# A change to a kernel

A Trainium2 kernel in raw Bass. Each change is traced through the code before it is run; then its result is given, and at the end why.

## The inputs

From the reference program:

~~~python
D_MODEL = 1024
BATCH = 1
SEQ = 128
DEPTH = 1
DEC_BATCH = 1
DEC_SEQ = 1024
PAST_LEN = 256
GRID_W = 64
CONV_W = D_MODEL // 2
DN_HEADS = 4
DK = 128
DV = 128
QK_W = DN_HEADS * DK
V_W = DN_HEADS * DV
D_MIX = CONV_W + V_W
D_FF = ((8 * D_MODEL // 3 + 127) // 128) * 128
CHUNK = 64
EPS = 1e-6
IN_COLS = 3 * CONV_W + 2 * QK_W + 2 * V_W + 4 * DN_HEADS
kernel_name = "hybrid_conv_gdn_diffusion_step"
_drawn_inputs = setup_inputs
def setup_inputs(seed: int = 0) -> dict:
    key = jax.random.key(seed)
    ks = jax.random.split(key, 24)
    nrm = lambda k, shape, s: jax.random.normal(k, shape, jnp.float32) * s
    dt = jnp.exp(jax.random.uniform(ks[10], (DEPTH, 2, DN_HEADS), jnp.float32,
                                    np.log(1e-3), np.log(1e-1)))
    return {
        "x_prompt": nrm(ks[0], (BATCH, SEQ, D_MODEL), 1.0),
        "x_sample": nrm(ks[1], (DEC_BATCH, DEC_SEQ, D_MODEL), 1.0),
        "state_deltanet": nrm(ks[2], (DEC_BATCH, DEPTH, 2, DN_HEADS, DK, DV), 0.3),
        "c": nrm(ks[3], (DEC_BATCH, D_MODEL), 1.0),
        "c_ctx": nrm(ks[4], (D_MODEL,), 1.0),
        "w_ada": nrm(ks[5], (DEPTH, D_MODEL, 6 * D_MODEL), 0.5 * D_MODEL ** -0.5),
        "b_ada": nrm(ks[6], (DEPTH, 6 * D_MODEL), 0.02),
        "norm1_w": 1.0 + nrm(ks[7], (DEPTH, D_MODEL), 0.02),
        "w_in": nrm(ks[8], (DEPTH, D_MODEL, IN_COLS), D_MODEL ** -0.5),
        "conv_a_w": nrm(ks[9], (DEPTH, 3, CONV_W), 0.5),
        "qkv_conv_w": nrm(ks[11], (DEPTH, 3, 2 * QK_W + V_W), 0.5),
        "a_log": jnp.log(jax.random.uniform(ks[12], (DEPTH, 2, DN_HEADS), jnp.float32, 1.0, 16.0)),
        "dt_bias": dt + jnp.log(-jnp.expm1(-dt)),
        "o_norm_w": 1.0 + nrm(ks[13], (DEPTH, DV), 0.02),
        "w_out": nrm(ks[14], (DEPTH, D_MIX, D_MODEL), D_MIX ** -0.5),
        "norm2_w": 1.0 + nrm(ks[15], (DEPTH, D_MODEL), 0.02),
        "w_up": nrm(ks[16], (DEPTH, D_MODEL, 2 * D_FF), D_MODEL ** -0.5),
        "ffn_conv_w": nrm(ks[17], (DEPTH, 3, 3, D_FF), 1.0 / 3.0),
        "w_down": nrm(ks[18], (DEPTH, D_FF, D_MODEL), D_FF ** -0.5),
        "final_norm_w": 1.0 + nrm(ks[19], (D_MODEL,), 0.02),
    }
def setup_inputs(seed=0):
    import zlib
    import numpy as np
    out = dict(_drawn_inputs(seed))
    spreads = {}
    factors = {'state_deltanet': 2.838, 'o_norm_w': 22.394, 'norm2_w': 8.0, 'final_norm_w': 8.153}
    for name, (base, spread) in spreads.items():
        noise = np.random.default_rng([zlib.crc32(name.encode()), seed]).standard_normal(out[name].shape)
        drawn = base * np.exp(spread * noise) if base else spread * noise
        out[name] = __import__('jax').numpy.asarray(drawn.astype(out[name].dtype))
    for name, factor in factors.items():
        out[name] = (out[name] * factor).astype(out[name].dtype)
    return out
~~~

## The kernel

This version passes the check below. Parts that the changes do not touch are left out, as marked.

~~~python
import numpy as np
import concourse.bass as bass
from concourse import mybir
from concourse.alu_op_type import AluOpType as ALU
F32 = mybir.dt.float32
F32R = mybir.dt.float32r
I32 = mybir.dt.int32
ACT = mybir.ActivationFunctionType
P = 128
D = 1024
KT = D // P
LAT, CTX = 1024, 128
T = LAT + CTX
TW = 384
NT = T // TW
GRID = 64
ROWS = LAT // GRID
H = 4
TT_ = T // P
# ... lines 20 to 35 left out
N_QKV, N_AB, N_CONV, N_GATE = 12, 1, 12, 4
N_Z = N_QKV + N_AB + N_CONV + N_GATE
N_OUT = 8
GROUPS = 5
# ... lines 40 to 42 left out
U_OUT = N_Z
U_FFN = U_OUT + N_OUT
U_TAIL = U_FFN + 1 + 12 * GROUPS
N_SPLIT = U_TAIL + 5
B_FFN = U_FFN
B_TAIL = B_FFN + 1 + 16 * GROUPS
# ... lines 49 to 68 left out
class Tally:
    def __init__(self, sem):
        self.sem, self.n, self.i, self.per, self.n0 = sem, 0, None, 0, 0
    def inc(self, ins):
        ins.then_inc(self.sem, 1)
        self.n += 1
        return self.n
    def value(self, n=None):
        n = self.n if n is None else n
        return n if self.i is None else self.i * self.per + n
# ... lines 79 to 84 left out
def build(nc, const, preds, xT, s0, wts, y_out, s_out, yc_d, g_d):
# ... lines 86 to 88 left out
    def place(name, shape, dt, off=None):
        n = 4
        for s in shape[1:]:
            n *= s
        if off is None:
            off = at[0]
            at[0] += (n + 31) // 32 * 32
        return nc.alloc_sbuf_tensor_at(name, shape, dt, offset=off)
# ... lines 97 to 103 left out
    onw = place("onw", [P, 1], F32)
# ... lines 105 to 107 left out
    wH = place("wH", [P, 2, D], F32R)
    wL = place("wL", [P, 2, D], F32R)
    R0 = at[0]
    def blk(n):
        return R0 + n * BLK
    assert blk(35) < 229344
    hH = place("hH", [P, KT, T], F32R, blk(0))
    hL = place("hL", [P, KT, T], F32R, blk(8))
    X = place("X", [P, KT, T], F32, blk(16))
    QKV = place("QKV", [P, 12, T], F32, blk(16))
# ... lines 118 to 123 stand in the diff
    ccb = place("ccb", [P, T], F32, blk(31))
# ... lines 125 to 130 stand in the diff
    def tail_place(name, shape, dt=F32):
        n = 4
        for s in shape[1:]:
            n *= s
        o = off[0]
        off[0] += n
        assert off[0] <= 229344, name
        return place(name, shape, dt, o)
# ... lines 139 to 146 left out
    def dplace(name, shape):
# ... lines 148 to 152 left out
            doff[0] += n
            return place(name, shape, F32, o)
        return tail_place(name, shape)
# ... lines 156 to 173 stand in the diff
    G = place("G", [P, GS + ZC], F32, blk(32))
    fa = place("fa", [P, 2, T], F32, blk(32) + ((GS + ZC) * 4 + 31) // 32 * 32)
# ... lines 176 to 181 stand in the diff
    ps = nc.alloc_psum_tensor("ps", [P, 8, 512], F32)
    def mat(name):
        k = C_MAT + MATS.index(name) * P
        return cst[:, k:k + P]
    def pred(level, upper):
        return prd[:, 2 * level + upper, :]
    def bank3(side, n):
# ... lines 189 to 197 stand in the diff
    side_free = [s["side_free0"], s["side_free1"]]
    dot = [0]
    def plain(eng):
# ... lines 201 to 208 left out
    def units(eng, lo, hi, body):
        n = (hi - lo) // 4
        if n > 1:
            with eng.Fori(0, n) as i:
                for u in range(4):
                    body(i * 4 + (lo + u), lo + u, i)
        else:
            n = 0
        for w in range(lo + 4 * n, hi):
            body(w, w, 0)
    def landed(w4, i):
        return (i + (w4 // RAW + 1)) * 16
    ORDER = {
# ... lines 222 to 228 left out
    STEP, N_STEP = {}, {}
    for e, order in ORDER.items():
        for scan in (False, True):
# ... lines 232 to 234 left out
    SEM = {(e, scan): s[("scan_" if scan else "pre_") + e] for e in ORDER for scan in (False, True)
           if N_STEP[e, scan]}
    with nc.Block() as block:
        @block.sync
        def _(sp):
            sp.dma_start(cst[:], const).then_inc(s["cst_in"], 16)
            def load(w, w4, i):
                sp.dma_start(raw[:, w4 % RAW, :], wts[w]).then_inc(raw_in[w4 % RAW], 16)
            for w in range(RAW):
                load(w, w, 0)
            sp.dma_start(X[:, 0:4, :], xT[:, 0:4, :]).then_inc(s["x_in"], 16)
            def after_ada(w, w4, i):
                sp.wait_ge(s["ada_used"], w - RAW + 1)
                load(w, w4, i)
            def after_split(w, w4, i):
                sp.wait_ge(s["wl_ready"], w - RAW - N_ADA + 1)
                load(w, w4, i)
# ... lines 252 to 281 stand in the diff
                    scan = name.isupper()
                    if scan not in parts:
                        continue
                    t = tile if scan else (tile[0], tile[1] + 1)
                    for d in range(2):
                        def after(e, of, dd, back=0):
# ... lines 288 to 290 left out
                            eng.wait_ge(SEM[e, of.isupper()], t[0] * n + ((t[1] - back) * n + STEP[e, of, dd]))
                        stage(name, d, t, after).then_inc(SEM[me, scan], 1)
# ... lines 293 to 318 left out
        def small(k):
            first = ps[:, k, 0:1]
# ... lines 321 to 348 left out
                    return gp.tensor_tensor(b["QD"][:], b["QE"][:], b["qkv"][:, 0:H, :], ALU.mult)
                after("act", "at", d)
                return gp.tensor_tensor(b["AT"][:], b["AT"][:], bh(mat(("OU", "OL")[d])), ALU.mult)
# ... lines 352 to 357 left out
        def delta_act(act):
# ... lines 359 to 362 left out
            def stage(name, d, t, after):
# ... lines 364 to 375 left out
                if name in ("e1", "e2"):
                    r, scale, f = (b["R1"], -1.0, GE) if name == "e1" else (b["R2"], 1.0, NG)
# ... lines 378 to 423 left out
                    return V.tensor_tensor(b["R1"][:], heads(P0), bh(mat(f"E{d}")), ALU.add)
                if name == "g2":
                    after("dve", "pt", d, 1)
                    return V.tensor_tensor(b["R2"][:], heads(P0), bh(mat(f"I{d}")), ALU.add)
# ... lines 428 to 431 left out
                    return V.tensor_tensor(b["A"][:], heads(P1), b["R1"][:], ALU.mult)
# ... lines 433 to 436 left out
                    return V.tensor_tensor(b["PT"][:], heads(P0), b["R2"][:], ALU.mult)
# ... lines 438 to 440 left out
                    return V.tensor_tensor(b["AT32"][:], heads(P1), bh(mat("D32")), ALU.mult)
# ... lines 442 to 446 left out
                    return V.tensor_tensor(b["T"][:], b["X"][:], bh(cst[:, k:k + Q]), ALU.mult)
                if name == "t1":
                    after("dve", "t0", d)
                    return V.tensor_tensor(b["T"][:], b["T"][:], bh(cst[:, C_SUB:C_SUB + Q]), ALU.add)
# ... lines 451 to 465 left out
                    return V.tensor_tensor(blocks(b["TT"][:]), spread(b["Tt"][:]), mask4("D32"), ALU.mult)
# ... lines 467 to 483 left out
                    return V.tensor_tensor(b["TT"][:], b["TT"][:], heads(P1), ALU.add)
# ... lines 485 to 498 left out
                    return V.tensor_tensor(b["vnew"][r], b["U"][r], heads(S1)[r], ALU.subtract)
# ... lines 500 to 520 left out
        def delta_pe(pe):
            M = nc.tensor.matmul
# ... lines 523 to 618 left out
        def _(pool):
            pool.dma_start(X[:, 4:8, :], xT[:, 4:8, :]).then_inc(s["x_in1"], 16)
            pool.dma_start(prd[:], preds).then_inc(s["prd_in"], 16)
            def low(u, u4):
                pool.wait_ge(s["wh_ready"], u + 1)
                nc.gpsimd.tensor_tensor(wL[:, u4 % 2, :], raw[:, u4 % RAW, :],
                                        wH[:, u4 % 2, :].bitcast(F32), ALU.subtract).then_inc(s["wl_ready"], 1)
            low(0, 0)
            low(1, 1)
            units(pool, 2, U_CONV + 2, lambda u, u4, i: low(u, u4))
            for j in range(4):
# ... lines 630 to 637 stand in the diff
                pool.wait_ge(side_free[w % 2], w // 2 + 1)
# ... lines 639 to 648 stand in the diff
                pool.wait_ge(s["pH_ready"], cnt)
                nc.gpsimd.tensor_tensor(pL[:, slot, :], fa[:, f % 2, :], pH[:, slot, :].bitcast(F32),
                                        ALU.subtract).then_inc(s["pL_ready"], 1)
            low(U_FFN + 2, U_FFN + 2)
# ... lines 653 to 666 left out
        def _(act):
# ... lines 668 to 672 left out
            last.then_inc(s["act_step"], 1)
            def ada_rows(m):
# ... lines 675 to 677 left out
                for j in range(2):
                    last = A(modrow[:, m % 2, 512 * j:512 * j + 512], ps[0:2, 4 + 2 * (m % 2) + j, :], ACT.Copy)
# ... lines 680 to 696 stand in the diff
                act.wait_ge(s["act_step"], astep.value())
                A(rs[:], rs[:], ACT.Exp, scale=-0.5).then_inc(s["rstd_ready"], 1)
            def norm_high(k, ubuf, shift):
                act.wait_ge(s["mod_ready"], 2)
                for b in range(KT):
                    act.wait_ge(s["u_ready"], 8 * k + b + 1)
# ... lines 703 to 711 stand in the diff
            def high(u, u4, i, done=None):
                act.wait_ge(raw_in[u4 % RAW], landed(u4 + N_ADA, i))
                A(wH[:, u4 % 2, :], raw[:, u4 % RAW, :], ACT.Copy).then_inc(s["wh_ready"], 1)
            high(0, 0, 0)
# ... lines 716 to 741 left out
            def norm_qk(n):
                act.wait_ge(s["qkv_done"], N_QKV)
                if n:
                    act.wait_ge(s["qm_done"], n)
                A(qn[:], QKV[:, n, :], ACT.Square).then_inc(s["qs_ready"], 1)
                for j in range(NT):
                    act.wait_ge(s["qs_done"], NT * n + (j + 1 if j < 1 else NT))
                    A(qn[:, j * TW:j * TW + TW], ps[:, 6 + (NT * n + j) % 2, 0:TW], ACT.Ln,
                      bias=biases[:, 0:1]).then_inc(s["qs_read"], 1)
                act.wait_ge(s["qs_read"], NT * n + NT)
                A(qn[:], qn[:], ACT.Exp, scale=-0.5, bias=(biases[:, 1:2] if n < H else 0.0)).then_inc(s["qr_ready"], 1)
            b = N_QKV
            act.wait_ge(s["blk_done"], b + 1)
# ... lines 755 to 757 left out
            last.then_inc(side_free[b % 2], 1)
            for j in range(4):
                for k in range(3):
                    b = U_CONV + 3 * j + k
                    act.wait_ge(s["blk_done"], b + 1)
# ... lines 763 to 780 stand in the diff
                    last = A(tb[:, n * TW:n * TW + TW], bank3(b % 2, n), ACT.Tanh, scale=0.5)
                last.then_inc(s["tanh_done"], 1)
            act.wait_ge(s["abt_ready"], 1)
            act.wait_ge(s["tanh_done"], N_QKV + N_GATE)
            act.wait_ge(side_free[(N_Z - 1) % 2], (N_Z - 1) // 2 + 1)
            ab = ps[:, 6, 0:TT_ * 16].rearrange("p (t c) -> p t c", c=16)
            A(gA[:], ab[:, :, 0:8], ACT.Exp, scale=-1.0).then_inc(s["g_act"], 1)
            act.wait_ge(s["g_dve"], 2)
            A(gL[:], gA[:], ACT.Ln)
            A(gC[:], gC[:], ACT.Exp, scale=-1.0).then_inc(s["g_act"], 1)
            act.wait_ge(s["g_act"], 2)
            A(gC[:], gC[:], ACT.Ln, bias=biases[:, 2:3])
            A(cst[:, C_ALOG:C_ALOG + 8], cst[:, C_ALOG:C_ALOG + 8], ACT.Exp).then_inc(s["g_act"], 1)
            act.wait_ge(s["g_pe"], 1)
# ... lines 795 to 799 left out
            act.wait_ge(s["g_dve"], 5)
            A(field(GG), gp(0), ACT.Copy)
            A(field(NG), gp(0), ACT.Copy, scale=-1.0)
            A(v4(gB), gp(0), ACT.Exp)
            A(field(KE), gp(1), ACT.Exp)
# ... lines 805 to 832 stand in the diff
            act.wait_ge(s["ffn_init"], 1)
            def gt_block(f, side):
                if not isinstance(f, int) or f:
                    act.wait_ge(s["fc_done"], f)
                evac_rows(side, gs, gc, 1).then_inc(side_free[side], 1)
            def gelu(f, f4):
                act.wait_ge(s["fc_done"], f + 1)
                A(fa[:, f4 % 2, :], fa[:, f4 % 2, :], ACT.Gelu_apprx_tanh).then_inc(s["gelu_done"], 1)
            def p_high(f, f4, slot, side, nfree):
                act.wait_ge(side_free[side], nfree)
                A(pH[:, slot, :], fa[:, f4 % 2, :], ACT.Copy).then_inc(s["pH_ready"], 1)
# ... lines 844 to 846 left out
            with act.Fori(0, GROUPS) as g:
# ... lines 848 to 856 left out
                for j in range(4):
                    act.wait_ge(s["blk_done"], g * 16 + (b0 + 8 + 2 * j + 2))
                    high(g * 12 + (ub0 + 8 + j + 2), ub0 + 8 + j + 2, g * 3)
            f0 = 4 * GROUPS
            act.wait_ge(s["blk_done"], B_TAIL + 1)
# ... lines 862 to 864 left out
            act.wait_ge(s["blk_done"], B_TAIL + 2)
            high(U_TAIL + 3, U_TAIL + 3, 0)
            p_high(f0, f0, 0, (B_TAIL + 1) % 2, (B_TAIL + 1) // 2 + 1)
            gelu(f0 + 1, f0 + 1)
# ... lines 869 to 875 stand in the diff
            V.memset(biases[:, 0:1], EPS)
            V.memset(biases[:, 1:2], -0.5 * float(np.log(P)))
# ... lines 878 to 880 left out
            V.tensor_scalar(onw[:], cst[:, C_ON:C_ON + 1], 0.5, None, ALU.mult).then_inc(s["oz"], 1)
            dve.wait_ge(s["act_step"], 1)
# ... lines 883 to 899 left out
            def norm_apply(k, scl, ubuf, rs, shift):
                dve.wait_ge(s["rstd_ready"], k + 1)
                def u_of(b):
# ... lines 903 to 907 left out
                    last.then_inc(s["u_ready"], 1)
                u_of(0)
                for b in range(KT):
                    if b + 1 < KT:
                        u_of(b + 1)
                    dve.wait_ge(s["hH_ready"], 8 * k + b + 1)
                    dve.wait_ge(s["u_ready"], 8 * k + b + 1)
                    for which, (lo, hi) in enumerate(((0, LAT), (LAT, T))):
                        last = V.scalar_tensor_tensor(hL[:, b, lo:hi], ubuf[:, b % 2, lo:hi],
# ... lines 917 to 922 stand in the diff
            norm_apply(0, sc1, ub, rstd, 0)
            add_bias(2, 6, 3)
            scale_of(sc2, 4, C_N2)
            dve.wait_ge(s["hL_ready"], 8)
# ... lines 927 to 929 left out
            step = Tally(s["dve_step"])
# ... lines 931 to 942 left out
            def qkv_block(b, b4, chain):
# ... lines 944 to 951 left out
                src = (lambda t: t[:]) if isinstance(b, int) else (lambda t: t[:].unsqueeze(1))
                V.scalar_tensor_tensor(dst, src(tb), 1.0, src(acc), ALU.add, ALU.mult).then_inc(s["qkv_done"], 1)
# ... lines 954 to 961 left out
            def norm_qk(b):
                n = b - B_NORM - 1
                if 0 <= n < 2 * H:
                    dve.wait_ge(s["qr_ready"], n + 1)
                    V.tensor_tensor(QKV[:, n, :], QKV[:, n, :], qn[:], ALU.mult).then_inc(s["qm_done"], 1)
            for j in range(4):
# ... lines 968 to 973 left out
                dve.wait_ge(s["conv_done"], N_QKV + j)
                per = TW // GRID
                for n in range(NT):
                    rows = min(per, ROWS - n * per)
                    V.tensor_tensor(zs[:, n * per:n * per + rows, 1:GRID + 1],
                                    bank3(b % 2, n)[:, 0:rows * GRID].rearrange("p (r c) -> p r c", c=GRID),
                                    ccb[:, n * TW:n * TW + rows * GRID].rearrange("p (r c) -> p r c", c=GRID), ALU.mult)
                V.tensor_tensor(zc[:, 1:CTX + 1], bank3(b % 2, NT - 1)[:, TW - CTX:TW], ccb[:, LAT:T],
                                ALU.mult).then_inc(side_free[b % 2], 1)
                dve.wait_ge(side_free[b % 2], b // 2 + 1)
# ... lines 984 to 991 stand in the diff
                for n in range(NT):
                    last = V.tensor_tensor(ccb[:, n * TW:n * TW + TW], bank3(b % 2, n), acc[:, n * TW:n * TW + TW],
                                           ALU.mult)
                last.then_inc(side_free[b % 2], 1)
                norm_qk(b)
            for g in range(N_GATE):
                b = U_GATE + g
                dve.wait_ge(s["tanh_done"], N_QKV + g + 1)
                if g:
                    dve.wait_ge(s["gate_out"], 16 * g)
# ... lines 1002 to 1010 left out
            V.tensor_tensor(gB[:], ab[:, :, 8:16], b8(C_DTB), ALU.add).then_inc(s["g_dve"], 1)
            dve.wait_ge(s["g_dve"], 1)
            V.scalar_tensor_tensor(gC[:], gB[:], -1.0, gB[:], ALU.mult, ALU.max)
            V.tensor_scalar(gA[:], gA[:], 1.0, None, ALU.add).then_inc(s["g_dve"], 1)
# ... lines 1015 to 1017 left out
            V.scalar_tensor_tensor(la[:], gB[:], 0.0, gC[:], ALU.max, ALU.add).then_inc(s["g_dve"], 1)
            dve.wait_ge(s["g_dve"], 3)
            V.scalar_tensor_tensor(la[:], la[:], -1.0, b8(C_ALOG), ALU.mult, ALU.mult).then_inc(s["g_dve"], 1)
            dve.wait_ge(s["g_dve"], 4)
# ... lines 1022 to 1024 left out
            V.tensor_copy(field(BT), v4(gA)).then_inc(s["g_dve"], 1)
            dve.wait_ge(s["g_act"], 4)
            V.tensor_tensor(field(BG), v4(gA), v4(gB), ALU.mult)
            V.tensor_tensor(field(GE), field(GG), v4(gL), ALU.subtract).then_inc(s["sc_tab"], 1)
            dve.wait_ge(s["gate_out"], 16 * N_GATE)
            V.memset(oT[:], 0.0).then_inc(s["oz"], 1)
# ... lines 1031 to 1044 stand in the diff
                for n in range(NT):
                    lo, hi = n * TW, min((n + 1) * TW, LAT)
                    last = V.scalar_tensor_tensor(xs(lo, hi), bank3(side, n)[:, 0:hi - lo], mod[:, gate * 8 + ob, 0:1],
# ... lines 1048 to 1050 left out
                last.then_inc(side_free[side], 1)
            dve.wait_ge(s["x2_in"], 16)
            for ob in range(KT):
# ... lines 1054 to 1059 stand in the diff
            V.memset(G[:], 0.0).then_inc(s["ffn_init"], 1)
            gs = G[:, 0:GS].rearrange("p (r c) -> p r c", c=GRID + 2)
            gc = G[:, GS:GS + ZC]
            fch = Tally(s["dve_step"])
            fch.n = step.n
            def conv9(f, f4, side, nfree):
                dve.wait_ge(side_free[side], nfree)
# ... lines 1067 to 1070 left out
                first = True
                for dy in range(3):
                    for dx in range(3):
                        src = gs[:, dy:dy + ROWS, dx:dx + GRID]
                        if first:
                            V.tensor_scalar(dst, src, w(3 * dy + dx), None, ALU.mult) if dy != 1 else None
                            last = V.tensor_scalar(dctx, gc[:, 0:CTX], w(3), None, ALU.mult)
                            first = False
# ... lines 1079 to 1115 left out
            dve.wait_ge(s["pL_ready"], f0)
            conv9(f0 + 1, f0 + 1, B_TAIL % 2, B_TAIL // 2 + 1)
            product(f0, f0, (B_TAIL + 1) % 2, B_TAIL + 2)
            product(f0 + 1, f0 + 1, (B_TAIL + 2) % 2, B_TAIL + 3)
            for ob in range(KT):
# ... lines 1121 to 1126 stand in the diff
                if b >= 2:
                    dve.wait_ge(s[f"y_out{b % 2}"], 16 * (b // 2))
                V.scalar_tensor_tensor(yb[:, b % 2, :], X[:, b, :], cst[:, C_NF + b:C_NF + b + 1], rstd3[:],
                                       ALU.mult, ALU.mult).then_inc(s["y_ready"], 1)
        @block.tensor
        def _(pe):
            M = nc.tensor.matmul
# ... lines 1134 to 1141 left out
            def turn(m):
                pe.wait_ge(s["modrow_ready"], m + 1)
                for b in range(KT):
# ... lines 1145 to 1198 stand in the diff
                if n or j == 2 or not isinstance(base, int):
                    pe.wait_ge(s["qs_read"], base * NT + (m - 1))
                M(ps[:, 6 + m % 2, 0:TW], mat("ones"), qn[:, j * TW:j * TW + TW], start=True,
                  stop=True).then_inc(s["qs_done"], 1)
# ... lines 1203 to 1207 left out
            units(pe, B_NORM + 1 + 2 * H, N_Z, lambda u, u4, i: model_block(u, u4, (u4 % 2, i * 2 + u4 // 2), no_wait))
# ... lines 1209 to 1212 left out
            last.then_inc(s["abt_ready"], 1)
            pe.wait_ge(s["g_dve"], 4)
# ... lines 1215 to 1218 left out
            for k in range(2):
                last = M(ps[:, 7, 144 + 72 * k:216 + 72 * k], mat(f"CB{k}"), la[:].rearrange("p t c -> p (t c)"),
                         start=True, stop=True)
# ... lines 1222 to 1263 stand in the diff
    from concourse.bass_utils import run_bass_kernel_spmd
    f = lambda a: np.asarray(a, dtype=np.float32)
    cols = lambda a: f(a).reshape(-1, P).T
# ... lines 1267 to 1273 left out
    xT = np.ascontiguousarray(tok.T.reshape(KT, P, T).transpose(1, 0, 2))
# ... lines 1275 to 1281 left out
    blk = lambda lo: unit(wi[:, lo:lo + P])
# ... lines 1283 to 1304 left out
    ins = {"const": const, "preds": preds.reshape(P, -1, Q), "xT": xT, "s0": s0, "wts": wts}
    dts = {"preds": I32}
# ... lines 1307 to 1313 stand in the diff
    yt = r["y"].transpose(1, 0, 2).reshape(D, T).T
    return (np.ascontiguousarray(yt[LAT:])[None], np.ascontiguousarray(yt[:LAT])[None],
            np.ascontiguousarray(r["st"].transpose(1, 2, 0, 3))[None, None])
~~~

## The check

Each version is built for the chip and then run in the instruction-level simulator with its race detector on. The run must end, and the outputs must be finite and agree with the reference within bounds. A version can fail by a data race, a semaphore race, a deadlock, NaN or inf, wrong values, a read of memory that it has not written, or a refusal by the build. The simulator fills memory that was never written with NaN and refuses most reads of bytes that still belong to an earlier tile.

## Change 1, to the kernel above

~~~diff
--- before.py
+++ after.py
@@ -118,6 +118,7 @@
     sq = place("sq", [P, 2, T], F32, blk(28))
     rstd = place("rstd", [P, T], F32, blk(30))
     ub = place("ub", [P, 2, T], F32, blk(31))
+    ss = place("ss", [P, T], F32, blk(15))
     ZS, ZC = ROWS * (GRID + 2), CTX + 2
     zp = place("zp", [P, ZS + ZC], F32, blk(28))
     acc = place("acc", [P, T], F32, blk(30))
@@ -125,6 +126,8 @@
     tb = place("tb", [P, T], F32, blk(32))
     abT = place("abT", [2 * 2 * H, T], F32, blk(33))
     modrow = place("modrow", [2, 2, D], F32, blk(33))
+    ycH = place("ycH", [P, T], F32R, blk(32))
+    ycL = place("ycL", [P, T], F32R, blk(31))
     qn = place("qn", [P, T], F32, blk(34))
     oT = place("oT", [P, H, T], F32, blk(28))
     off = [blk(32)]
@@ -156,18 +159,19 @@
     for d in range(2):
         b = {}
         b["qkv"] = dplace(f"dqkv{d}", [P, 12, P])
-        for nm in ("R1", "R2", "A", "AT", "AT32", "TT", "kbg", "ke", "QD", "PT", "U", "W", "vnew", "Sa", "Sb"):
+        for nm in ("R1", "R2", "A", "AT", "AT32", "TT", "kbg", "ke", "QD", "PT", "U", "W", "vnew"):
             b[nm] = dplace(f"{nm}{d}", [P, H, P])
+        for nm in ("Sa", "Sb"):
+            b[nm] = tail_place(f"{nm}{d}", [P, H, P])
         b["QE"], b["Xf"], b["vb"] = b["kbg"], b["A"], b["R1"]
         for nm in ("T", "Tt", "X"):
             b[nm] = dplace(f"{nm}{d}", [P, H, Q])
         b["sc"] = dplace(f"sc_{d}", [P, 32])
         b["cd"] = dplace(f"cd{d}", [P, 8])
         dl.append(b)
-    osq = place("osq", [P, 2, T], F32, blk(24))
-    ors = place("ors", [P, T], F32, blk(26))
-    ogt = place("ogt", [P, 2, T], F32, blk(32))
-    om = place("om", [P, T], F32, blk(27))
+    osq = place("osq", [P, H, T], F32, blk(4))
+    ors = place("ors", [P, H, T], F32, blk(12))
+    og = place("og", [P, H, T], F32, blk(24))
     pH = place("pH", [P, 4, T], F32R, blk(24))
     pL = place("pL", [P, 4, T], F32R, blk(28))
     GS = (ROWS + 2) * (GRID + 2)
@@ -176,6 +180,8 @@
     sq2 = place("sq2", [P, 2, T], F32, blk(24))
     rstd2 = place("rstd2", [P, T], F32, blk(26))
     ub2 = place("ub2", [P, 2, T], F32, blk(27))
+    ss2 = place("ss2", [P, T], F32, blk(29))
+    ss3 = place("ss3", [P, T], F32, blk(5))
     sq3 = place("sq3", [P, 2, T], F32, blk(0))
     rstd3 = place("rstd3", [P, T], F32, blk(2))
     yb = place("yb", [P, 2, T], F32, blk(3))
@@ -189,9 +195,9 @@
         return ps[:, 3 * side + n, 0:TW]
     names = ("cst_in prd_in x_in x_in1 s0_in0 s0_in1 st_out0 st_out1 bias_set z_init ffn_init oz "
              "wh_ready wl_ready ada_used modrow_ready modps_ready mod_ready qs_ready qs_done qs_read qr_ready qm_done sc_ready sq_ready "
-             "sq_used rstd_ready u_ready hH_ready hL_ready blk_done side_free0 side_free1 conv_step "
-             "conv_done tanh_done qkv_done yc_out gate_out abt_ready g_act g_dve g_pe sc_tab pre_pe pre_act pre_dve "
-             "pre_pool scan_pe scan_dve scan_pool x2_in yc_in0 yc_in1 gt_in0 gt_in1 o_sq o_st o_rs o_m mixH mixL fc_done gelu_done "
+             "sq_used st_done rstd_ready u_ready hH_ready hL_ready blk_done side_free0 side_free1 conv_step "
+             "conv_done tanh_done qkv_done yc_out0 yc_out1 yc_high yc_low gate_out abt_ready g_act g_dve g_pe sc_tab pre_pe pre_act pre_dve "
+             "pre_pool scan_pe scan_dve scan_pool x2_in yH_in0 yH_in1 yL_in0 yL_in1 gt_in o_sq o_st o_ln o_rs o_m mixH mixL fc_done gelu_done "
              "pH_ready pL_ready y_ready y_out0 y_out1 dve_step act_step").split()
     s = {n: nc.alloc_semaphore(n) for n in names}
     raw_in = [nc.alloc_semaphore(f"raw_in{k}") for k in range(RAW)]
@@ -252,30 +258,20 @@
             units(sp, RAW, N_ADA + RAW, after_ada)
             ahead = N_ADA + U_OUT + 2 + RAW
             units(sp, N_ADA + RAW, ahead, after_split)
-            for (e, scan), sem in SEM.items():
-                sp.wait_ge(sem, TT_ * N_STEP[e, scan])
+            for d in range(2):
+                sp.wait_ge(SEM["act", False], (TT_ - 1) * N_STEP["act", False] + STEP["act", "cp", d])
+            sp.dma_start(og[:], g_d).then_inc(s["gt_in"], 16)
+            sp.dma_start(X[:], xT).then_inc(s["x2_in"], 16)
+            sp.wait_ge(SEM["dve", True], TT_ * N_STEP["dve", True])
             for d in range(2):
                 sp.dma_start(s_out[:, d, :, :], dl[d]["Sa"][:]).then_inc(s[f"st_out{d}"], 16)
-            for j in range(2):
-                sp.dma_start(ogt[:, j, :], yc_d[:, j, :]).then_inc(s[f"yc_in{j}"], 16)
-            for d in range(2):
-                sp.wait_ge(s[f"st_out{d}"], 16)
-            sp.dma_start(X[:], xT).then_inc(s["x2_in"], 16)
-            for j in range(2, 4):
-                sp.wait_ge(s["mixL"], j - 1)
-                sp.dma_start(ogt[:, j % 2, :], yc_d[:, j, :]).then_inc(s[f"yc_in{j % 2}"], 16)
-            for h in range(H):
-                if h < 2:
-                    sp.wait_ge(s["mixL"], h + 3)
-                else:
-                    sp.wait_ge(s["o_m"], h - 1)
-                sp.dma_start(ogt[:, h % 2, :], g_d[:, h, :]).then_inc(s[f"gt_in{h % 2}"], 16)
             units(sp, ahead, N_UNITS, after_split)
             for b in range(KT):
                 sp.wait_ge(s["y_ready"], b + 1)
                 sp.dma_start(y_out[:, b, :], yb[:, b % 2, :]).then_inc(s[f"y_out{b % 2}"], 16)
             for k in range(2):
                 sp.wait_ge(s[f"y_out{k}"], 16 * KT // 2)
+                sp.wait_ge(s[f"st_out{k}"], 16)
         def delta_run(eng, me, stage, between=None):
             def run(tile, parts):
                 for name in ORDER[me]:
@@ -630,8 +626,11 @@
                 for k in range(3):
                     w = U_CONV + 3 * j + k
                     low(w + 2, w + 2)
-                pool.wait_ge(side_free[w % 2], w // 2 + 1)
-                pool.dma_start(yc_d[:, j, :], ccb[:]).then_inc(s["yc_out"], 16)
+                pool.wait_ge(s["yc_high"], j + 1)
+                nc.gpsimd.tensor_tensor(ycL[:], ccb[:], ycH[:].bitcast(F32), ALU.subtract).then_inc(s["yc_low"], 1)
+                pool.dma_start(yc_d[:, j, :], ycH[:]).then_inc(s["yc_out0"], 16)
+                pool.wait_ge(s["yc_low"], j + 1)
+                pool.dma_start(yc_d[:, 4 + j, :], ycL[:]).then_inc(s["yc_out1"], 16)
             for g in range(N_GATE):
                 w = U_GATE + g
                 low(w + 2, w + 2)
@@ -639,10 +638,14 @@
                 pool.dma_start(g_d[:, g, :], acc[:]).then_inc(s["gate_out"], 16)
             pool.wait_ge(s["gate_out"], 16 * N_GATE)
             delta_pool(pool)
-            for k in range(KT):
-                pool.wait_ge(s["mixH"], k + 1)
-                src = ogt[:, k % 2, :] if k < 4 else om[:]
-                nc.gpsimd.tensor_tensor(hL[:, k, :], src, hH[:, k, :].bitcast(F32),
+            for (e, scan), sem in SEM.items():
+                pool.wait_ge(sem, TT_ * N_STEP[e, scan])
+            for j in range(2):
+                pool.dma_start(hH[:, 2 * j:2 * j + 2, :], yc_d[:, 2 * j:2 * j + 2, :]).then_inc(s[f"yH_in{j}"], 16)
+                pool.dma_start(hL[:, 2 * j:2 * j + 2, :], yc_d[:, 4 + 2 * j:6 + 2 * j, :]).then_inc(s[f"yL_in{j}"], 16)
+            for h in range(H):
+                pool.wait_ge(s["mixH"], h + 1)
+                nc.gpsimd.tensor_tensor(hL[:, 4 + h, :], oT[:, h, :], hH[:, 4 + h, :].bitcast(F32),
                                         ALU.subtract).then_inc(s["mixL"], 1)
             units(pool, U_OUT + 2, U_FFN + 2, lambda u, u4, i: low(u, u4))
             def p_low(f, slot, cnt):
@@ -680,17 +683,17 @@
                 last.then_inc(s["modrow_ready"], 1)
             astep = Tally(s["act_step"])
             astep.n = 1
-            def norm_stats(k, sqb, rs, side):
-                for b in range(KT):
-                    if k == 0:
-                        act.wait_ge(s["x_in"] if b < 4 else s["x_in1"], 16)
-                    else:
-                        xb = (U_OUT, B_TAIL + 3)[k - 1] + b
-                        act.wait_ge(side_free[xb % 2], xb // 2 + 1)
-                    if b >= 2:
-                        act.wait_ge(s["sq_used"], 8 * k + b - 1)
-                    A(sqb[:, b % 2, :], X[:, b, :], ACT.Square).then_inc(s["sq_ready"], 1)
-                act.wait_ge(s["sq_used"], 8 * k + KT)
+            def square(k, b, sqb, total):
+                if k == 0:
+                    act.wait_ge(s["x_in"] if b < 4 else s["x_in1"], 16)
+                else:
+                    xb = (U_OUT, B_TAIL + 3)[k - 1] + b
+                    act.wait_ge(side_free[xb % 2], xb // 2 + 1)
+                if b >= 3:
+                    act.wait_ge(s["sq_used"], 7 * k + b - 2)
+                A(sqb[:, b % 2, :] if b else total[:], X[:, b, :], ACT.Square).then_inc(s["sq_ready"], 1)
+            def norm_rstd(k, rs, side):
+                act.wait_ge(s["st_done"], k + 1)
                 for n in range(NT):
                     last = A(rs[:, n * TW:n * TW + TW], bank3(side, n), ACT.Ln, scale=1.0 / D, bias=biases[:, 0:1])
                 astep.inc(last)
@@ -703,9 +706,11 @@
                     A(hH[:, b, 0:LAT], ubuf[:, b % 2, 0:LAT], ACT.Identity, bias=mod[:, shift * 8 + b, 0:1])
                     A(hH[:, b, LAT:T], ubuf[:, b % 2, LAT:T], ACT.Identity,
                       bias=mod[:, shift * 8 + b, 1:2]).then_inc(s["hH_ready"], 1)
+            for b in range(KT):
+                square(0, b, sq, ss)
             ada_rows(0)
             ada_rows(1)
-            norm_stats(0, sq, rstd, 0)
+            norm_rstd(0, rstd, 0)
             norm_high(0, ub, 0)
             for m in range(2, 6):
                 ada_rows(m)
@@ -763,18 +768,24 @@
                     high(b + 2, b + 2, 0)
                     if k == 0:
                         if j:
-                            act.wait_ge(s["yc_out"], 16 * j)
+                            act.wait_ge(s["yc_out1"], 16 * j)
                         for n in range(NT):
                             last = A(ccb[:, n * TW:n * TW + TW], bank3(b % 2, n), ACT.Copy)
                         last.then_inc(side_free[b % 2], 1)
+                    if k == 2:
+                        act.wait_ge(side_free[b % 2], b // 2 + 1)
+                        act.wait_ge(s["qkv_done"], N_QKV)
+                        if j:
+                            act.wait_ge(s["yc_out0"], 16 * j)
+                        A(ycH[:], ccb[:], ACT.Copy).then_inc(s["yc_high"], 1)
                     if 0 <= b - B_NORM < 2 * H:
                         norm_qk(b - B_NORM)
             for g in range(N_GATE):
                 b = U_GATE + g
                 act.wait_ge(s["blk_done"], b + 1)
                 high(b + 2, b + 2, 0)
-                act.wait_ge(side_free[(b - 2) % 2], (b - 2) // 2 + 1)
-                act.wait_ge(s["qkv_done"], N_QKV)
+                if g == 0:
+                    act.wait_ge(s["yc_out0"], 16 * 4)
                 if g:
                     act.wait_ge(side_free[(b - 1) % 2], (b - 1) // 2 + 1)
                 for n in range(NT):
@@ -805,28 +816,26 @@
             A(field(CD0), gp(2), ACT.Exp)
             A(field(CD1), gp(3), ACT.Exp).then_inc(s["g_act"], 1)
             delta_act(act)
-            for j in range(4):
-                act.wait_ge(s[f"yc_in{j % 2}"], 16 * (j // 2 + 1))
-                A(hH[:, j, :], ogt[:, j % 2, :], ACT.Copy).then_inc(s["mixH"], 1)
             act.wait_ge(SEM["dve", True], TT_ * N_STEP["dve", True])
             for h in range(H):
-                A(osq[:, h % 2, :], oT[:, h, :], ACT.Square).then_inc(s["o_sq"], 1)
+                A(osq[:, h, :], oT[:, h, :], ACT.Square).then_inc(s["o_sq"], 1)
+            for h in range(H):
                 act.wait_ge(s["o_st"], h + 1)
-                if h:
-                    act.wait_ge(s["dve_step"], h)
                 for n in range(NT):
-                    last = A(ors[:, n * TW:n * TW + TW], bank3((h + 1) % 2, n), ACT.Ln, scale=1.0 / P,
+                    last = A(ors[:, h, n * TW:n * TW + TW], bank3(h % 2, n), ACT.Ln, scale=1.0 / P,
                              bias=biases[:, 0:1])
-                astep.inc(last)
-                act.wait_ge(s["act_step"], astep.value())
-                A(ors[:], ors[:], ACT.Exp, scale=-0.5).then_inc(s["o_rs"], 1)
+                last.then_inc(s["o_ln"], 1)
+            for h in range(H):
+                act.wait_ge(s["o_ln"], h + 1)
+                A(ors[:, h, :], ors[:, h, :], ACT.Exp, scale=-0.5).then_inc(s["o_rs"], 1)
+            for h in range(H):
                 act.wait_ge(s["o_m"], h + 1)
-                A(hH[:, 4 + h, :], om[:], ACT.Copy).then_inc(s["mixH"], 1)
-            def out_unit(b, b4, i):
+                A(hH[:, 4 + h, :], oT[:, h, :], ACT.Copy).then_inc(s["mixH"], 1)
+            for b in range(U_OUT, U_FFN):
                 act.wait_ge(s["blk_done"], b + 1)
-                high(b + 2, b4 + 2, i)
-            units(act, U_OUT, U_FFN, lambda u, u4, i: out_unit(u, u4, i))
-            norm_stats(1, sq2, rstd2, 1)
+                high(b + 2, b + 2, 0)
+                square(1, b - U_OUT, sq2, ss2)
+            norm_rstd(1, rstd2, 1)
             norm_high(1, ub2, 3)
             gs = G[:, 0:GS].rearrange("p (r c) -> p r c", c=GRID + 2)
             gc = G[:, GS:GS + ZC]
@@ -869,7 +878,9 @@
             act.wait_ge(s["blk_done"], B_TAIL + 3)
             high(U_TAIL + 4, U_TAIL + 4, 0)
             p_high(f0 + 1, f0 + 1, 1, (B_TAIL + 2) % 2, (B_TAIL + 2) // 2 + 1)
-            norm_stats(2, sq3, rstd3, 1)
+            for b in range(KT):
+                square(2, b, sq3, ss3)
+            norm_rstd(2, rstd3, 1)
         @block.vector
         def _(dve):
             V = nc.vector
@@ -917,6 +928,13 @@
                                                       mod[:, shift * 8 + b, which:which + 1],
                                                       hH[:, b, lo:hi].bitcast(F32), ALU.add, ALU.subtract)
                     last.then_inc(s["hL_ready"], 1)
+            def add_square(k, b, sqb, total):
+                dve.wait_ge(s["sq_ready"], 8 * k + b + 1)
+                if b > 1:
+                    dve.wait_ge(s["sq_used"], 7 * k + b - 1)
+                V.tensor_tensor(total[:], total[:], sqb[:, b % 2, :], ALU.add).then_inc(s["sq_used"], 1)
+            for b in range(1, KT):
+                add_square(0, b, sq, ss)
             add_bias(0, 2, 1)
             scale_of(sc1, 1, C_N1)
             dve.wait_ge(s["mod_ready"], 2)
@@ -984,8 +1002,8 @@
                 dve.wait_ge(s["qkv_done"], N_QKV)
                 if j:
                     dve.wait_ge(side_free[(b - 2) % 2], (b - 2) // 2 + 1)
+                norm_qk(b)
                 conv3(chain, lambda t: cst[:, C_CA + 4 * t + j:C_CA + 4 * t + j + 1], s["conv_done"])
-                norm_qk(b)
                 b += 1
                 dve.wait_ge(s["blk_done"], b + 1)
                 dve.wait_ge(s["conv_done"], N_QKV + j + 1)
@@ -1031,14 +1049,12 @@
             dve.wait_ge(s["oz"], 2)
             delta_dve(dve)
             dve.wait_ge(SEM["dve", True], TT_ * N_STEP["dve", True])
+            dve.wait_ge(s["gt_in"], 16)
             for h in range(H):
                 dve.wait_ge(s["o_rs"], h + 1)
-                if h:
-                    dve.wait_ge(s["mixL"], 4 + h)
-                step.inc(V.tensor_tensor(om[:], oT[:, h, :], ors[:], ALU.mult))
+                step.inc(V.tensor_tensor(oT[:, h, :], oT[:, h, :], ors[:, h, :], ALU.mult))
                 dve.wait_ge(s["dve_step"], step.value())
-                dve.wait_ge(s[f"gt_in{h % 2}"], 16 * (h // 2 + 1))
-                V.scalar_tensor_tensor(om[:], om[:], onw[:, 0:1], ogt[:, h % 2, :], ALU.mult,
+                V.scalar_tensor_tensor(oT[:, h, :], oT[:, h, :], onw[:, 0:1], og[:, h, :], ALU.mult,
                                        ALU.mult).then_inc(s["o_m"], 1)
             def residual(b, side, ob, gate):
                 xs = (lambda lo, hi: X[:, ob, lo:hi])
@@ -1054,6 +1070,9 @@
                 b = U_OUT + ob
                 dve.wait_ge(s["blk_done"], b + 1)
                 residual(b, b % 2, ob, 2)
+                if ob > 1:
+                    add_square(1, ob - 1, sq2, ss2)
+            add_square(1, KT - 1, sq2, ss2)
             dve.wait_ge(side_free[(U_FFN - 1) % 2], (U_FFN - 1) // 2 + 1)
             norm_apply(1, sc2, ub2, rstd2, 3)
             dve.wait_ge(s["hL_ready"], 16)
@@ -1121,6 +1140,9 @@
                 b = B_TAIL + 3 + ob
                 dve.wait_ge(s["blk_done"], b + 1)
                 residual(b, b % 2, ob, 5)
+                if ob > 1:
+                    add_square(2, ob - 1, sq3, ss3)
+            add_square(2, KT - 1, sq3, ss3)
             dve.wait_ge(side_free[(B_TAIL + 10) % 2], (B_TAIL + 10) // 2 + 1)
             dve.wait_ge(s["rstd_ready"], 3)
             for b in range(KT):
@@ -1145,54 +1167,70 @@
                     last = M(ps[:, 3, 16 * m + 2 * b:16 * m + 2 * b + 2], modrow[:, m % 2, P * b:P * b + P],
                              mat("ident")[0:2, 0:2], start=True, stop=True)
                 last.then_inc(s["modps_ready"], 1)
-            def stats(k, sqb, side):
-                for b in range(KT):
-                    pe.wait_ge(s["sq_ready"], 8 * k + b + 1)
-                    for n in range(NT):
-                        last = M(bank3(side, n), mat("ones"), sqb[:, b % 2, n * TW:n * TW + TW],
-                                 start=(b == 0), stop=(b == KT - 1))
-                    last.then_inc(s["sq_used"], 1)
+            def stats(k, total, side):
+                pe.wait_ge(s["sq_used"], 7 * k + 7)
+                for n in range(NT):
+                    last = M(bank3(side, n), mat("ones"), total[:, n * TW:n * TW + TW], start=True, stop=True)
+                last.then_inc(s["st_done"], 1)
             pe.wait_ge(s["sc_ready"], 2)
             ada(0)
             ada(1)
             turn(0)
             turn(1)
-            stats(0, sq, 0)
+            stats(0, ss, 0)
             for m in range(2, 6):
                 ada(m)
                 if m >= 3:
                     turn(m - 1)
             turn(5)
             pe.wait_ge(s["mod_ready"], 3)
-            def product_block(slot, side, kts, left, right, ready):
+            def product_step(side, k, kts, left, right):
+                rh, rl = right(k)
+                for w, lo in ((wH, False), (wL, True)):
+                    lhs = left(w, k)
+                    for n in range(NT):
+                        c = slice(n * TW, n * TW + TW)
+                        last = M(bank3(side, n), lhs, rh[:, c], start=(k == 0 and not lo),
+                                 stop=(lo and k == kts - 1))
+                        if not lo:
+                            M(bank3(side, n), lhs, rl[:, c], start=False, stop=False)
+                return last
+            def product_block(side, kts, left, right, ready):
                 for k in range(kts):
                     ready(k)
-                    rh, rl = right(k)
-                    for w, lo in ((wH, False), (wL, True)):
-                        lhs = left(w, k)
-                        for n in range(NT):
-                            c = slice(n * TW, n * TW + TW)
-                            last = M(bank3(side, n), lhs, rh[:, c], start=(k == 0 and not lo),
-                                     stop=(lo and k == kts - 1))
-                            if not lo:
-                                M(bank3(side, n), lhs, rl[:, c], start=False, stop=False)
+                    last = product_step(side, k, kts, left, right)
                 last.then_inc(s["blk_done"], 1)
+            def h_of(k):
+                return hH[:, k, :], hL[:, k, :]
+            def w_of(u4):
+                return lambda w, k: w[:, u4 % 2, k * P:k * P + P]
             def model_block(u, u4, free, ready):
                 pe.wait_ge(s["wl_ready"], u + 1)
                 if free[1] is not None:
                     pe.wait_ge(side_free[free[0]], free[1])
-                product_block(u4 % 2, free[0], KT, lambda w, k: w[:, u4 % 2, k * P:k * P + P],
-                              lambda k: (hH[:, k, :], hL[:, k, :]), ready)
+                product_block(free[0], KT, w_of(u4), h_of, ready)
+            def model_pair(u, b, ready):
+                for k in range(KT):
+                    ready(k)
+                    for o in range(2):
+                        if k == 0:
+                            pe.wait_ge(s["wl_ready"], u + o + 1)
+                            if b + o >= 2:
+                                pe.wait_ge(side_free[(b + o) % 2], (b + o) // 2)
+                        last = product_step((b + o) % 2, k, KT, w_of(u + o), h_of)
+                        if k == KT - 1:
+                            last.then_inc(s["blk_done"], 1)
             no_wait = lambda k: None
             h1_ready = lambda k: pe.wait_ge(s["hL_ready"], k + 1)
-            for u in range(4):
-                model_block(u, u, (u % 2, u // 2 or None), h1_ready)
+            model_pair(0, 0, h1_ready)
+            for u in (2, 3):
+                model_block(u, u, (u % 2, u // 2), no_wait)
             units(pe, 4, B_NORM, lambda u, u4, i: model_block(u, u4, (u4 % 2, i * 2 + u4 // 2), no_wait))
             model_block(B_NORM, B_NORM, (B_NORM % 2, B_NORM // 2), no_wait)
             def norm_qk(k, n, base):
-                if k not in (2, 4, 6):
+                if k not in (4, 5, 6):
                     return
-                j = k // 2 - 1
+                j = k - 4
                 m = NT * n + j
                 if j == 0:
                     pe.wait_ge(s["qs_ready"], base + (n + 1))
@@ -1222,42 +1260,58 @@
             last.then_inc(s["g_pe"], 1)
             delta_pe(pe)
             for h in range(H):
-                side = (h + 1) % 2
                 pe.wait_ge(s["o_sq"], h + 1)
                 if h >= 2:
-                    pe.wait_ge(s["o_rs"], h - 1)
+                    pe.wait_ge(s["o_ln"], h - 1)
                 for n in range(NT):
-                    last = M(bank3(side, n), mat("ones"), osq[:, h % 2, n * TW:n * TW + TW], start=True, stop=True)
+                    last = M(bank3(h % 2, n), mat("ones"), osq[:, h, n * TW:n * TW + TW], start=True, stop=True)
                 last.then_inc(s["o_st"], 1)
-            pe.wait_ge(s["o_rs"], 3)
-            units(pe, U_OUT, U_FFN, lambda u, u4, i: model_block(
-                u, u4, (u4 % 2, i * 2 + u4 // 2),
-                lambda k: pe.wait_ge(s["mixL"], k + 1)))
+            pe.wait_ge(s["o_ln"], H)
+            def mix_ready(k):
+                if k < 4:
+                    pe.wait_ge(s[f"yH_in{k // 2}"], 16)
+                    pe.wait_ge(s[f"yL_in{k // 2}"], 16)
+                else:
+                    pe.wait_ge(s["mixL"], k - 3)
+            model_pair(U_OUT, U_OUT, mix_ready)
+            for u in range(U_OUT + 2, U_FFN):
+                model_block(u, u, (u % 2, u // 2), no_wait)
             pe.wait_ge(side_free[1], (B_FFN - 2) // 2 + 1)
-            stats(1, sq2, 1)
+            stats(1, ss2, 1)
             pe.wait_ge(s["rstd_ready"], 2)
-            model_block(U_FFN, U_FFN, (B_FFN % 2, B_FFN // 2), lambda k: pe.wait_ge(s["hL_ready"], 9 + k))
-            def down(u, u4, b, bdyn, fis, width, p0):
+            model_pair(U_FFN, B_FFN, lambda k: pe.wait_ge(s["hL_ready"], 9 + k))
+            def p_of(k):
+                return pH[:, k, :], pL[:, k, :]
+            def down(u, u4, b, bdyn, fis, width, p0, first):
+                left = lambda o: lambda w, k: w[:, u4 % 2, (k * width + o) * P:(k * width + o) * P + P]
                 pe.wait_ge(s["wl_ready"], u + 1)
-                for o in range(width):
+                if first:
+                    pe.wait_ge(s["pL_ready"], p0 + (fis - 1))
+                    for o in range(2):
+                        pe.wait_ge(side_free[(b + o) % 2], bdyn + (b + o) // 2)
+                        for k in range(fis - 1):
+                            product_step((b + o) % 2, k, fis, left(o), p_of)
+                    pe.wait_ge(s["pL_ready"], p0 + fis)
+                    for o in range(2):
+                        product_step((b + o) % 2, fis - 1, fis, left(o), p_of).then_inc(s["blk_done"], 1)
+                for o in range(2 if first else 0, width):
                     pe.wait_ge(side_free[(b + o) % 2], bdyn + (b + o) // 2)
-                    product_block(u4 % 2, (b + o) % 2, fis,
-                                  lambda w, k: w[:, u4 % 2, (k * width + o) * P:(k * width + o) * P + P],
-                                  lambda k: (pH[:, k, :], pL[:, k, :]),
-                                  lambda k: pe.wait_ge(s["pL_ready"], p0 + (k + 1)))
+                    product_block((b + o) % 2, fis, left(o), p_of, no_wait)
             with pe.Fori(0, GROUPS) as g:
-                for k in range(8):
+                for k in range(1, 8):
                     u, b = U_FFN + 1 + k, B_FFN + 1 + k
                     model_block(g * 12 + u, u, (b % 2, g * 8 + b // 2), no_wait)
                 for j in range(4):
                     u, b = U_FFN + 9 + j, B_FFN + 9 + 2 * j
-                    down(g * 12 + u, u, b, g * 8, 4, 2, g * 4)
-            for k in range(3):
+                    down(g * 12 + u, u, b, g * 8, 4, 2, g * 4, j == 0)
+                u, b = U_FFN + 13, B_FFN + 17
+                model_block(g * 12 + u, u, (b % 2, g * 8 + b // 2), no_wait)
+            for k in range(1, 3):
                 model_block(U_TAIL + k, U_TAIL + k, ((B_TAIL + k) % 2, (B_TAIL + k) // 2), no_wait)
             for j in range(2):
-                down(U_TAIL + 3 + j, U_TAIL + 3 + j, B_TAIL + 3 + 4 * j, 0, 2, 4, 4 * GROUPS)
+                down(U_TAIL + 3 + j, U_TAIL + 3 + j, B_TAIL + 3 + 4 * j, 0, 2, 4, 4 * GROUPS, j == 0)
             pe.wait_ge(side_free[1], (B_TAIL + 9) // 2 + 1)
-            stats(2, sq3, 1)
+            stats(2, ss3, 1)
 def kernel(x_prompt, x_sample, state_deltanet, c, c_ctx, w_ada, b_ada, norm1_w, w_in, conv_a_w, qkv_conv_w,
            a_log, dt_bias, o_norm_w, w_out, norm2_w, w_up, ffn_conv_w, w_down, final_norm_w):
     import concourse.bacc as bacc
@@ -1307,7 +1361,7 @@
     args = [nc.dram_tensor(k, v.shape, dts.get(k, F32), kind="ExternalInput").ap() for k, v in ins.items()]
     y = nc.dram_tensor("y", (P, KT, T), F32, kind="ExternalOutput").ap()
     st = nc.dram_tensor("st", (P, 2, H, P), F32, kind="ExternalOutput").ap()
-    yc = nc.dram_tensor("yc", (P, 4, T), F32, kind="Internal").ap()
+    yc = nc.dram_tensor("yc", (P, 8, T), F32R, kind="Internal").ap()
     gd = nc.dram_tensor("gd", (P, 4, T), F32, kind="Internal").ap()
     build(nc, *args, y, st, yc, gd)
     r = run_bass_kernel_spmd(nc, [ins], core_ids=[0]).results[0]
~~~

### Trace

1. Hunks in order.
 - `ss` at blk(15), over hL[:,7]. `ycH` at blk(32), over `tb`. `ycL` at blk(31), over `ccb`.
 - `Sa`/`Sb` move to `tail_place`. `osq` moves to blk 4-8, `ors` to 12-16, `og` to 24-28. `ss2` is at blk 29, `ss3` at blk 5.
 - Semaphores: `st_done`, `yc_out0/1`, `yc_high`, `yc_low`, `yH_in*`, `yL_in*`, `gt_in` and `o_ln` are new.
 - SP: early loads of `og` and X, `st_out` waited only at the end.
 - Pool: ycL subtract, two stores per j, reloads into hH/hL.
 - ACT: `square`/`norm_rstd`, `ycH` copy, batched output norm, unrolled output blocks.
 - DVE: `add_square`, `norm_qk` before `conv3`, in-place oT.
 - PE: one-shot `stats`, `model_pair`, `norm_qk` at k=4,5,6, rotated FFN loop, `down(first)`.
 - `yc` DRAM becomes 8 slices of F32R.

2. Norm sums. `square` b=0 writes `total`, and b=1,2 fill slots 1,0. b=3 waits `sq_used` 7k+1, which `add_square(1)` gives, so slot 1 is free. b=7 waits 7k+5, given by b=5. `add_square(2)` waits `sq_used` 7k+1, so the in-place sum is ordered on DVE. Seven increments give 7k+7, which `stats` awaits: 7, 14, 21. `ss` lies on hL[:,7]; DVE writes that only after `rstd_ready`, which follows `st_done`. `ss2` lies on oT[:,1]; `square(1,0)` follows `blk_done`, hence `mixL` 4, by when pool has read oT. `ss3` is hH[:,5], last read by PE before block B_TAIL+3. All three hold.

3. Conv outputs. ACT at k=2 waits `side_free[b%2]` for b itself and `qkv_done` 12, so ccb is final and tb is free. Pool waits `yc_high` j+1 and subtracts in place at the same addresses, element over element. The ycL store waits `yc_low`. ACT's next ccb write waits `yc_out1` 16*j. That also proves the subtract of j-1 finished reading ycH, so the ycH rewrite for j=1..3 is safe.

4. Could the first gate overwrite ycH under the j=3 subtract? `tb` is ycH's memory. The only added wait is `yc_out0` 16*4. That store is issued behind the subtract on pool's queue without waiting for `yc_low` 4. The `blk_done` chain reaches only low(U_GATE), which pool issued before the subtract. So the order rests on a pool DMA completing after a pool compute issued in front of it. The Trainium skill's GPSIMD reference says consecutive Pool instructions are not a barrier between the Q7 cores, while the software descriptors are generated on Q7 cores in stream order. The subtract is about 2.5 us by that reference's rate, and the 590 KB store behind it costs more than 3 us, so the values survive. This remains a possible data race, not a certain one.

5. Is the last ycL store ever awaited? ACT waits `yc_out1` up to 48 only. DVE's `V.memset(oT[:], 0.0)` covers blk 31 after `gate_out` 64, and pool later reads yc_d[:,7]. The gate stores follow on the same pool queue. In the passing version the fourth `yc_out` was likewise awaited nowhere: the name is now gone, so no omitted line can use it. The check accepted that queue ordering. The same shape should be accepted here.

6. Types. The DMAs between `ycH`/`ycL`, `yc_d` and hH/hL carry F32R on both sides, and all are on pool. The DMA page allows a float32r destination only from GpSimd, so these are legal. GpSimd operands are all in SBUF.

7. Moving `norm_qk(b)` before `conv3`: DVE has already consumed block b, so PE has run its qs steps, and ACT can finish qr without that conv. PE's j=k-4 gives 0,1,2; m=2 waits `qs_read` 1. No cycle appears.

8. Early SP loads. Both `cp` steps of tile 8 are awaited, and later pre stages read `b["qkv"]`. Whether another unprinted reader touches QKV is left out. `og` and X occupy blks 16-28, while oT starts at 28.

9. State. `Sa` sits in the tail at blk 32 or above, and `G` is memset there later. `st_out` is not awaited before that. SP's later raw loads (units from U_OUT+2+RAW) share the queue and feed blocks that DVE consumes before `V.memset(G[:]...)`; by the ordering of step 5 this chains. The s0 load line is left out, so its order against abT cannot be settled. Per direction the dl set loses 4096 B from `dplace`; the tail total cannot be formed from the printed lines.

10. Output norm. `osq` h is hH[:,4+h]; ACT overwrites it after all four `o_st`. `ors` h is hL[:,4+h]; pool overwrites it after `mixH` h+1, behind `o_m` h+1. Statistics banks alternate, and h=2 waits `o_ln` 1. ACT enters this phase on DVE's scan total only, yet it writes dl memory; the final DVE steps consume PE's last products. Pool waits for every SEM before its reloads.

11. Pairs. U_OUT=29: side 1 needs 14 (odds 1..27), side 0 needs 15 (evens 0..28). B_FFN=37: needs 18 and 19, both reachable. Units 37 and 38 have high and low issued, since b+2 reaches 38. The two accumulation groups use disjoint banks. Weight slots are odd/even by unit.

12. FFN rotation. Block B_FFN+17=54 needs side 0 at 27, equal to the old formula at g+1. For g=4 its unit is U_TAIL and its block B_TAIL=118, and the tail then starts at k=1. `down(first)` at b=46 waits 23 and 23 before any `blk_done` for 46. Block 45 is freed by DVE, and ACT waits for that before its own wait for 48, so no cycle follows. pL waits are g*4+3, then g*4+4. Tail j=0 waits 21, then 22, with sides freed by both products. Final stats: block 127 is side 1, count 64, matched.

13. Weighing. No deadlock, no count error and no wrong value was found. The riskiest access is the g=0 Tanh into `tb` over `ycH`. It is covered only by `act.wait_ge(s["yc_out0"], 16 * 4)` and pool's queue order, and a strict race detector could flag it. The late `st_out` wait comes next. Forecast: it more likely passes, with a data race as the main alternative.

Verdict before the run: it passes the check (chance of passing: 62 in 100).

### Result

The version failed with a data race.

~~~text
RaceCondition: Single-core race (core 0)
WRITE(tb_73) without proper synchronization with prior op READ(ycH_76) which is Pool instruction #44, but this WRITE is only synchronized with Pool instructions through #42.
Prior Instruction I-405 :  PL TensorTensor wait:S[yc_high]>=4 out=[dt.float32r@ycL_77_set:[[1152, 128], [1, 1152]]] in=[dt.float32@ccb_72_set:[[1152, 128], [1, 1152]], dt.float32@ycH_76_set:[[1152, 128], [1, 1152]]] op=AluOpType.subtract  update:S[yc_low]++1
Current Instruction I-1100 : ACT Activation wait:S[yc_out0]>=64 out=[dt.float32@tb_73_set:[[1152, 128], [1, 384]]] in=[dt.float32@ps_set+1536:[[4096, 128], [1, 384]], 0, 0.5, 0] func=ActivationFunctionType.Tanh 
~~~

## Trying a fix

Step 4 found this. Prior Pool #44 (`I-405`) reads `ycH_76` for the j=3 subtract; current ACT `I-1100` writes `tb_73` after only `yc_out0` 64, synchronized through #42. Waiting `yc_out1` 64 supplies `yc_low` 4 and also closes step 5's unawaited last `ycL` store.

~~~diff
--- before.py
+++ after.py
@@ -787,4 +787,5 @@
                 if g == 0:
                     act.wait_ge(s["yc_out0"], 16 * 4)
+                    act.wait_ge(s["yc_out1"], 16 * 4)
                 if g:
                     act.wait_ge(side_free[(b - 1) % 2], (b - 1) // 2 + 1)
~~~

The fourth `ycL` store is issued after `yc_low` 4, so its completion orders the subtract before the Tanh, as the `yc_out1` waits already do for j=1 to 3. Four stores give exactly 64, and none needs a gate, so no cycle arises. No space changes. Later races that this one hid remain possible: the `osq` writes after only the DVE scan total, and `G` over `Sa`. Chance of passing: 70 in 100.

The patched version passed the check.

The run confirms that the race is closed; the patched version was not run on a chip. The patch cures it but adds more order than needed: the first Tanh now also waits for the fourth `ycL` store, which leaves from `blk(31)`, not `tb`'s `blk(32)`, so that overlap is given up. A wait for `yc_low` 4 in the same place would be narrower. That step 5's store needed a wait is not proven.

## Why change 1 failed

The deciding rule is that issue order on Pool in front of a DMA is not completion. By the Trainium skill's GPSIMD reference, an instruction's completion gates only what waits on its semaphore. A `ycH` store that has landed proves its own read of `ycH`, not the subtract's. Before the change `ycH` did not exist, and the first gate's wait on `qkv_done` covered `tb`'s own reader on DVE. Whether a chip would be harmed is unclear.

The trace in hindsight. Step 4 found the exact pair, then dismissed it: "so the values survive. This remains a possible data race". It let estimated durations stand for an order. The check names a data race as a failure in itself, and the printed waits showed no semaphore path: `yc_out1` was awaited only up to 48. That made the fault certain.

Step 3's `yc_out1` argument for j=1 to 3 holds; it does not reach j=3, where no later `ccb` write follows.

Step 5's unawaited last store was, by that step's own account, in the passing version too, and the failing run did not report it. The patched version awaits it, so its run says nothing of it. The step's reason, that the check accepts queue ordering, does not extend to a Pool compute instruction in front of a DMA. Steps 6 and 12 hold.

To carry over. When a change places a new buffer over an old one, list every reader of the new buffer and find, for the last trip too, a wait that follows from that reader's own completion; a DMA issued behind a Pool compute instruction does not prove that instruction finished.
